# A change to a kernel

A Trainium2 kernel in Tile. Each change is traced through the code before it is run; then its result is given, and at the end why.

## The inputs

From the reference program:

~~~python
D_MODEL = 1024
BATCH = 1
SEQ = 1024
DEPTH = 1
ATT_HEADS = 16
ATT_HEAD_DIM = 64
KV_LATENT = 128
IDX_HEADS = 8
IDX_DIM = 64
TOPK_MAX = 256
Q_BLOCK = 128
REL_BUCKETS = 32
REL_MAX_DIST = 128
SSM_INNER = 2 * D_MODEL
SSM_HEAD_DIM = 64
SSM_HEADS = SSM_INNER // SSM_HEAD_DIM
SSM_GROUPS = 4
SSM_HEADS_PER_GROUP = SSM_HEADS // SSM_GROUPS
SSM_STATE = 128
SSM_CONV = 4
SSM_CHUNK = 128
SSM_XBC = SSM_INNER + 2 * SSM_GROUPS * SSM_STATE
FFN_DIM = 2816
FFN_CONV = 3
EPS = 1e-6
IN_SPLITS = (
    ATT_HEADS * ATT_HEAD_DIM,
    KV_LATENT,
    IDX_HEADS * IDX_DIM,
    IDX_DIM,
    IDX_HEADS,
    SSM_INNER,
    SSM_XBC,
    SSM_HEADS,
    D_MODEL,
    D_MODEL,
)
IN_COLS = sum(IN_SPLITS)
MEM_TOKENS = 256
ROPE_THETA = 10000.0
RMS_EPS = 1e-6
NEG_INF = -1e30
MLA_HEADS = 8
Q_LORA = 256
KV_LORA = 128
MLA_NOPE = 64
MLA_ROPE = 32
MLA_QK = MLA_NOPE + MLA_ROPE
MLA_V = 64
MLA_W = MLA_HEADS * MLA_V
DIFF_HEADS = 4
DIFF_D = 32
DIFF_V = 2 * DIFF_D
MEM_HEADS = 4
def setup_inputs(seed=0):
    out = dict(first_inputs(seed))
    for name, value in second_inputs(seed + 1).items():
        if name != "x":
            out[name + "_2"] = value
    return out
def setup_inputs(seed=0):
    import zlib
    import numpy as np
    out = dict(_drawn_inputs(seed))
    spreads = {}
    factors = {'kv_norm': 5.002,
     'conv_ssm_b': 6.474,
     'conv_ffn_b': 7.479,
     'norm_g_2': 8.0,
     'mla_q_norm_g_2': 8.0,
     'mla_kv_norm_g_2': 8.0,
     'mla_qn_g_2': 8.0,
     'mla_kn_g_2': 8.0,
     'diff_qn_g_2': 8.0,
     'diff_kn_g_2': 8.0,
     'diff_lambda_2': 3.97,
     'diff_subln_g_2': 8.0,
     'mem_norm_g_2': 8.0,
     'mem_qn_g_2': 8.0,
     'mem_kn_g_2': 8.0}
    for name, (base, spread) in spreads.items():
        noise = np.random.default_rng([zlib.crc32(name.encode()), seed]).standard_normal(out[name].shape)
        drawn = base * np.exp(spread * noise) if base else spread * noise
        out[name] = __import__('jax').numpy.asarray(drawn.astype(out[name].dtype))
    for name, factor in factors.items():
        out[name] = (out[name] * factor).astype(out[name].dtype)
    return out
~~~

## The kernel

This version passes the check below. Parts that the changes do not touch are left out, as marked.

~~~python
import math
import numpy as np
import concourse.bacc as bacc
import concourse.bass as bass
import concourse.tile as tile
from concourse import mybir
F32 = mybir.dt.float32
F32R = mybir.dt.float32r
BF16 = mybir.dt.bfloat16
F16 = mybir.dt.float16
I32 = mybir.dt.int32
AF = mybir.ActivationFunctionType
ALU = mybir.AluOpType
AX = mybir.AxisListType
PSUM = bass.MemoryType.PSUM
DRAM = bass.MemoryType.DRAM
S = 1024
NB = 8
NEG = -1e30
TOPK = 256
EPS = 1e-6
# ... lines 22 to 106 left out
class Build:
    def __init__(self, nc, tc, I, out, dbg=None, stop=None):
        self.nc, self.tc, self.I, self.out = nc, tc, I, out
        self.dbg = dbg or (lambda *a: None)
        self.stop = stop
    def slab(self, name, dt=F32, shape=(128, 1024)):
        return self.sp.tile(list(shape), dt, name=name, tag="slab")
    def t4(self, name, dt=F32, shape=(128, 1024)):
        return self.tp.tile(list(shape), dt, name=name, tag="t4")
    def t2(self, name, dt=F32, shape=(128, 512)):
        return self.tp.tile(list(shape), dt, name=name, tag="t2")
    def sm(self, name, n, dt=F32):
        return self.mp.tile([128, n], dt, name=name, tag=f"m{n}", bufs=2 if n >= 128 else 8)
    def acc(self, name="acc"):
        return self.pa.tile([128, 1024], F32, name=name, tag="acc")
    def b1(self, name="b1"):
        return self.pb.tile([128, 512], F32, name=name, tag="b1")
    def tt(self, o, a, b, op):
        return self.nc.vector.tensor_tensor(o, a, b, op)
    def ts(self, o, a, s1, op0, s2=None, op1=None):
        if op1 is None:
            return self.nc.vector.tensor_scalar(o, a, s1, None, op0)
        return self.nc.vector.tensor_scalar(o, a, s1, s2, op0, op1)
    def stt(self, o, a, s, b, op0, op1):
        return self.nc.vector.scalar_tensor_tensor(out=o, in0=a, scalar=s, in1=b, op0=op0, op1=op1)
    def act(self, o, a, fn, **k):
        return self.nc.scalar.activation(o, a, fn, **k)
    def split(self, src, hi, lo):
        self.nc.scalar.copy(hi, src)
        self.tt(lo, src, hi.bitcast(F32), ALU.subtract)
# ... lines 137 to 144 left out
    def mm(self, out, l, r, start, stop):
        self.nc.tensor.matmul(out, l, r, start=start, stop=stop)
# ... lines 147 to 163 left out
        for _ in range(3):
# ... lines 165 to 167 left out
    def stats(self, tiles, gains=None):
        out = [self.b1("st") for _ in range(2)]
        ssum, n = None, len(tiles)
        for k, t in enumerate(tiles):
            sq = self.t4("sq")
            self.act(sq, t, AF.Square, **({} if gains is None else dict(scale=gains[:, k:k + 1])))
            if ssum is None:
                ssum = sq
            elif k < n - 1:
                self.tt(ssum, ssum, sq, ALU.add)
        for b in range(NB):
            bs = slice(b * 128, b * 128 + 128)
            for i, x in enumerate((ssum, sq)):
                self.mm(out[b // 4][:, (b % 4) * 128:(b % 4) * 128 + 128], x[:, bs], self.ones, i == 0, i == 1)
        return out
    def mean(self, v, st, cnt, add=EPS):
        for i, ps in enumerate(st):
            self.ts(v[:, 4 * i:4 * i + 4], ps.rearrange("p (b x) -> p b x", x=128)[:, :, 0], 1.0 / cnt, ALU.mult, add, ALU.add)
    def row_bcast(self, r, nblk=NB):
        dg = self.t4("dg")
        d3 = dg.rearrange("p (b x) -> p b x", x=128)
        self.tt(d3[:, :nblk, :], self.ident.unsqueeze(1).to_broadcast([128, nblk, 128]),
                r.unsqueeze(2).to_broadcast([128, nblk, 128]), ALU.mult)
        out = []
        for t in range(0, nblk * 128, 512):
            m = min(512, nblk * 128 - t)
            ps = self.b1("rb")
            self.mm(ps[:, :m], self.ones, dg[:, t:t + m], True, True)
            out.append(ps)
        return out
    def scale_rows(self, dst, src, g, rb):
        for i, ps in enumerate(rb):
            self.stt(dst[:, i * 512:i * 512 + 512], src[:, i * 512:i * 512 + 512], g, ps, ALU.mult, ALU.mult)
    def norm_T(self, tiles, cnt=1024.0):
        v, r = self.sm("ms", 8), self.sm("rinv", 8)
        self.mean(v, self.stats(tiles), cnt)
        self.rsqrt(r, v, 8)
        return self.row_bcast(r)
    def run(self):
        nc, tc, I = self.nc, self.tc, self.I
        with tc.tile_pool(name="const", bufs=1) as self.cp, \
                tc.tile_pool(name="wts", bufs=2) as self.wp, \
                tc.tile_pool(name="slabs", bufs=self.NSLAB) as self.sp, \
                tc.tile_pool(name="t4p", bufs=5) as self.tp4, \
                tc.tile_pool(name="t2p", bufs=6) as self.tp2, \
                tc.tile_pool(name="small", bufs=3) as self.mp, \
                tc.tile_pool(name="dram", bufs=1, space=DRAM) as self.dp, \
                tc.tile_pool(name="pacc", bufs=2, space=PSUM) as self.pa, \
                tc.tile_pool(name="pb1", bufs=4, space=PSUM) as self.pb:
            self.load_consts()
            with tc.tile_pool(name="ph1", bufs=1) as self.cp:
                att = self.block1()
            if att is None:
                return
            with tc.tile_pool(name="ph2", bufs=1) as self.cp:
                self.consts2()
                with tc.tile_pool(name="ph1b", bufs=2) as self.fp:
                    self.ffn(att)
# ... lines 226 to 232 stand in the diff
    def t2(self, name, dt=F32, shape=(128, 512)):
        return self.tp2.tile(list(shape), dt, name=name, tag="t2")
    def cload(self, name, src, shape, dt=F32):
        t = self.cp.tile(list(shape), dt, name=name)
        self.nc.sync.dma_start(t, src)
        return t
    def load_consts(self):
        I, nc = self.I, self.nc
        with self.tc.high_priority():
            cm = self.cload("cm", I["c_mats"], (128, 7, 128))
        self.ident, self.ones, self.tri = cm[:, 0, :], cm[:, 1, :], cm[:, 2, :]
        self.sel127, self.cdiag, self.bones, self.flip = cm[:, 3, :], cm[:, 4, :], cm[:, 5, :], cm[:, 6, :]
        nm = self.cload("norms", I["norms"], (128, 56))
        self.g_mix, self.g_ffn, self.g_fin, self.g_2, self.g_mem, self.g_ssm = (
            nm[:, 0:8], nm[:, 8:16], nm[:, 16:24], nm[:, 24:32], nm[:, 32:40], nm[:, 40:56])
# ... lines 248 to 252 left out
    def block1(self):
        nc, tc, I = self.nc, self.tc, self.I
        xt = []
        with tc.high_priority():
# ... lines 257 to 269 left out
        hs, hf = [], []
# ... lines 271 to 302 left out
        ps = self.acc("ctp")
# ... lines 304 to 311 left out
        self.gD = {k: self.dp.tile([8, 128, 1024], F32, name=k + "D") for k in ("w_ga", "w_gs")}
        fill = [("w_ga", t) for t in range(8)] + [("w_gs", t) for t in range(8)]
# ... lines 314 to 321 left out
        sc = {}
# ... lines 323 to 346 left out
        mk = self.topk(sc)
# ... lines 348 to 381 left out
    def ffn(self, att):
        nc, I = self.nc, self.I
# ... lines 384 to 389 left out
        for t in range(8):
            a = self.dense(I["w_ao"][t], ah)
            th, ms = self.t4("gal"), self.t4("msl")
# ... lines 393 to 419 left out
        for gn in FFN_GROUPS:
            ac = []
            for t in range(t0, t0 + gn):
# ... lines 423 to 435 left out
                p = (self.slab("fah", F32R), self.slab("fal", F32R) if t >= t0 + 2 else
                     self.fp.tile([128, 1024], F32R, name="fal", tag="fx"))
# ... lines 438 to 443 left out
        self.x2 = x1
        for t in range(8):
            self.dbg(f"x2_{t}", x1[t])
    def spill_split(self, dram, t, a, scale=1.0):
        hi, lo = self.t4("sph", F32R), self.t4("spl", F32R)
        self.act(hi, a, AF.Copy, scale=scale)
# ... lines 450 to 457 left out
    def ssm_scalars(self, dtr, dtb, alog):
        nc = self.nc
        P = self.cp
        def T(n):
            return P.tile([128, 8, 32], F32, name=n)
# ... lines 463 to 467 left out
        self.act(e, e, AF.Exp, scale=-1.0)
# ... lines 469 to 482 left out
        ps = self.b1("acm")
# ... lines 484 to 514 left out
        self.act(o, a, AF.Identity, scale=w[:, j, 3:4], bias=self.cb[:, j:j + 1])
# ... lines 516 to 518 left out
        self.act(th, o, AF.Tanh, scale=0.5)
        self.stt(o, th, 1.0, o, ALU.add, ALU.mult)
        return o
    def ssm_group(self, g, hs):
        nc, I = self.nc, self.I
# ... lines 524 to 530 left out
        for c in range(NB):
# ... lines 532 to 535 left out
            s3 = sg.rearrange("p (h l) -> p h l", h=8)
# ... lines 537 to 590 left out
        sq = []
# ... lines 592 to 604 left out
    def topk(self, sc):
# ... lines 606 to 608 left out
        M = self.cp
        def T(n, dt=F32):
            return M.tile([128, 6], dt, name=n)
# ... lines 612 to 614 left out
        def count(i, b, scalar, op):
            nc.vector.tensor_scalar(jk[:, :nn[b]], sc[b][:, :nn[b]], scalar, 0.0, op, ALU.add,
                                    accum_out=cnt[:, i:i + 1])
# ... lines 618 to 636 left out
        mk = {}
# ... lines 638 to 645 left out
        for i, b in enumerate(bs):
# ... lines 647 to 655 left out
            mk[b] = m
            self.dbg(f"mk{b}", m)
        return mk
    def near_bias(self):
        nc, I = self.nc, self.I
        rbt = self.cp.tile([32, 16], F32, name="relb")
        nc.sync.dma_start(rbt, I["rel_bias"])
        oh = self.t2("oh")
        nc.sync.dma_start(oh[:32, :384], I["c_onehot"])
        ps = self.b1("rbp")
        self.mm(ps[:16, :384], rbt, oh[:32, :384], True, True)
        rs = self.t2("rbs")
        nc.scalar.copy(rs[:16, :256], ps[:16, :256])
        nc.vector.memset(rs[:16, 256:384], NEG)
        d = self.dp.tile([16, 384], F32, name="rbD")
        nc.sync.dma_start(d, rs[:16, :384])
        nearD = self.dp.tile([16, 128, 256], F32, name="nearD")
        for i in range(4):
            rv = self.t4("nearv")
            nc.sync.dma_start(rv, bass.AP(tensor=d.tensor, offset=d.offset + i * 4 * 384,
                                          ap=[[1, 128], [384, 4], [1, 256]]))
            t = self.t4("near")
            for e in range(2):
                ps = self.b1("nearp")
                self.mm(ps, self.flip, rv[:, e * 512:e * 512 + 512], True, True)
# ... lines 681 to 695 stand in the diff
        nc.sync.dma_start(ct, cTD)
        cT = (self.slab("cTh", F32R), self.slab("cTl", F32R))
        self.split(ct, *cT)
        att = [None] * 8
        sums = [None] * 8
        st = {}
        def values(hq):
            wvh, wvl = self.load_w(I["wuv"][:, hq * 256:hq * 256 + 256], 256)
            vs = []
            for s in range(4):
                ps = self.b1("vps")
                for b in range(2):
                    bs = slice((2 * s + b) * 128, (2 * s + b) * 128 + 128)
                    for i, (x, y) in enumerate(((cT[0], wvh), (cT[1], wvh), (cT[0], wvl))):
                        self.mm(ps[:, b * 256:b * 256 + 256], x[:, bs], y[:, :256], i == 0, i == 2)
                v = self.slab("vst", F32R, (128, 2, 4, 2, 64))
                self.vsplit(v, ps.rearrange("p (b h d) -> p b h d", b=2, h=4))
                vs.append(v)
            return vs
        def head(h):
            if h % 4 == 0:
                st["v"] = values(h // 4)
            if h % 2 == 0:
                st["w"] = self.load_w(I["wuk"][:, h * 128:h * 128 + 256], 256)
                sums[h // 2] = self.sm("sums1", 16)
# ... lines 721 to 723 left out
            for i, (w, c) in enumerate(((wkh, cT[0]), (wkh, cT[1]), (wkl, cT[0]))):
                for t in range(2):
                    self.mm(ps[:, t * 512:t * 512 + 512], w[:, (h % 2) * 128:(h % 2) * 128 + 128],
                            c[:, t * 512:t * 512 + 512], i == 0, i == 2)
            K = (self.slab("kkh", F32R), self.slab("kkl", F32R))
            self.split(ps, *K)
# ... lines 730 to 774 stand in the diff
        if r is None:
            r = self.sm("rsums", 16)
            nc.vector.reciprocal(r, sums)
        R = self.t4("Rb")
        nc.scalar.copy(R.rearrange("p (a d) -> p a d", d=64), r.unsqueeze(2).to_broadcast([128, 16, 64]))
        for hf in range(2):
            rb = self.b1("Rt")
            for b in range(4):
                nc.tensor.transpose(rb[:, b * 128:b * 128 + 128], R[:, (4 * hf + b) * 128:(4 * hf + b) * 128 + 128], self.ident)
            self.tt(A[:, hf * 512:hf * 512 + 512], A[:, hf * 512:hf * 512 + 512], rb, ALU.mult)
    def consts2(self):
        nc, I = self.nc, self.I
        gr = self.cload("g_rows", bcast(I["g_rows"], 128, [[1, 384]]), (128, 384))
        self.g_mq, self.g_mk = gr[:, 0:96], gr[:, 96:192]
        self.g_dq, self.g_dk = gr[:, 192:224], gr[:, 224:256]
# ... lines 790 to 793 left out
        self.ident_r = self.cp.tile([128, 128], F32R, name="ident_r")
        nc.scalar.copy(self.ident_r, self.ident)
        self.cmask = self.cp.tile([128, 1024], BF16, name="cmask")
        nc.vector.memset(self.cmask[:, :896], 0.0)
        self.ts(self.cmask[:, 896:], self.cdiag, 1.0, ALU.mult)
        pos = self.cload("pos", I["pos"], (128, 8), I32)
        inv = self.cload("inv", I["c_inv"], (128, 16))
        pf = self.cp.tile([128, 8], F32, name="posf")
# ... lines 802 to 805 left out
        self.ts(k, an, 1.0 / (2 * math.pi), ALU.mult, 12582912.0, ALU.add)
        self.ts(k, k, -12582912.0, ALU.add)
        c1 = 6.28125
        c2 = float(np.float32(np.round((2 * math.pi - c1) * 2 ** 22) / 2 ** 22))
        c3 = 2 * math.pi - c1 - c2
        self.stt(r, k, -c1, an, ALU.mult, ALU.add)
        self.stt(r, k, -c2, r, ALU.mult, ALU.add)
        self.stt(r, k, -c3, r, ALU.mult, ALU.add)
        self.ts(r, r, 3.1415925, ALU.min, -3.1415925, ALU.max)
        self.sin = self.cp.tile([128, 8, 16], F32, name="sinT")
        self.cos = self.cp.tile([128, 8, 16], F32, name="cosT")
        self.act(self.sin, r, AF.Sin)
        self.act(k, r, AF.Abs)
        self.ts(k, k, -1.0, ALU.mult, math.pi / 2, ALU.add)
        self.act(self.cos, k, AF.Sin)
        lv = self.t2("lamv", F32, (128, 4, 32))
        nc.sync.dma_start(lv, bcast(I["lam_v"], 128, [[32, 4], [1, 32]]))
        l4 = lv.rearrange("p (a b) d -> p a b d", b=2)
        pr = self.t2("lamp", F32, (128, 2, 32))
        self.tt(pr, l4[:, :, 0, :], l4[:, :, 1, :], ALU.mult)
        ls = self.sm("lams", 2)
        nc.vector.tensor_reduce(ls, pr, AX.X, ALU.add)
        self.act(ls, ls, AF.Exp)
        self.nlam = self.cp.tile([128, 1], F32, name="nlam")
        self.tt(self.nlam, ls[:, 1:2], ls[:, 0:1], ALU.subtract)
# ... lines 831 to 836 stand in the diff
        nc = self.nc
        sq = self.t4("hsq")
        q3 = sq[:, :nh * d].rearrange("p (h d) -> p h d", h=nh)
        self.act(q3, x3, AF.Square)
        v, r = self.sm("hv", nh), self.sm("hr", nh)
        nc.vector.tensor_reduce(v, q3, AX.X, ALU.add)
        self.ts(v, v, 1.0 / d, ALU.mult, EPS, ALU.add)
        self.rsqrt(r, v, nh)
        if scale != 1.0:
            self.ts(r, r, scale, ALU.mult)
        self.tt(x3, x3, r.unsqueeze(2).to_broadcast([128, nh, d]), ALU.mult)
        self.tt(x3, x3, g.unsqueeze(1).to_broadcast([128, nh, d]), ALU.mult)
    def rope(self, x4, b0, nb, nh, out=None):
        out = x4 if out is None else out
# ... lines 851 to 853 left out
        ta, tb = self.t2("ra"), self.t2("rb_")
        a4 = ta[:, :n].rearrange("p (b h d) -> p b h d", b=nb, h=nh)
        b4 = tb[:, :n].rearrange("p (b h d) -> p b h d", b=nb, h=nh)
        x1, x2 = x4[..., 0:16], x4[..., 16:32]
        self.tt(a4, x2, sn, ALU.mult)
# ... lines 859 to 863 left out
    def proj_tok(self, hs, srcs):
        accs = [self.acc("pt0"), self.acc("pt1")]
        for w in range(2):
            wh, wl = self.load_w(srcs[w])
            for b in range(NB):
                o = accs[b // 4][:, (b % 4) * 256:(b % 4) * 256 + 256]
                for kk in range(4):
                    xh, xl = hs[w * 4 + kk]
                    c = slice(kk * 256, kk * 256 + 256)
                    bs = slice(b * 128, b * 128 + 128)
                    for i, (x, y) in enumerate(((xh, wh), (xl, wh), (xh, wl))):
                        self.mm(o, x[:, bs], y[:, c], w == 0 and kk == 0 and i == 0 and b % 2 == 0,
                                w == 1 and kk == 3 and i == 2 and b % 2 == 1)
        outs = []
        for i, a in enumerate(accs):
            s = self.slab("ptk")
            self.tt(s.rearrange("p (b c) -> p b c", b=4), a.rearrange("p (b c) -> p b c", b=4),
                    self.r2[:, 4 * i:4 * i + 4].unsqueeze(2).to_broadcast([128, 4, 256]), ALU.mult)
            outs.append(s)
        return outs
    def softmax(self, ps, n, mask, sm, P=None):
        nc = self.nc
        P = self.slab("P2") if P is None else P
        nm = self.sm("nm2", 1)
        if mask:
            nc.vector.tensor_tensor_reduce(out=P[:, :n], in0=ps[:, :n], in1=self.cmask[:, 1024 - n:],
                                           scale=-1.0, scalar=-NEG, op0=ALU.add, op1=ALU.min, accum_out=nm)
            self.act(P[:, :n], P[:, :n], AF.Exp, scale=-1.0, bias=nm, accum_out=sm)
        else:
            nc.vector.tensor_reduce(nm, ps[:, :n], AX.X, ALU.max, negate=True)
            self.act(P[:, :n], ps[:, :n], AF.Exp, bias=nm, accum_out=sm)
        return P
    def scores(self, passes, b, n):
        ps = self.acc("s2")
        m = max(n, 256)
        for i, (q, k) in enumerate(passes):
            for t in range(0, m, 512):
# ... lines 901 to 945 stand in the diff
        self.nc.scalar.copy(t[r], o[q])
# ... lines 947 to 953 stand in the diff
        for k in range(8):
            hi, lo = self.slab("h3h", F32R), self.slab("h3l", F32R)
            self.act(hi, x2[k], AF.Copy, scale=self.gg[:, k:k + 1])
            self.stt(lo, x2[k], self.gg[:, k:k + 1], hi.bitcast(F32), ALU.mult, ALU.subtract)
# ... lines 958 to 975 stand in the diff
        self.qkD = self.dp.tile([8, 2, 96, 2, 1024], F32, name="qkD")
# ... lines 977 to 988 stand in the diff
        def z2(t):
            a = self.dense(I["w_z2"][t], hs)
            az, th = self.t4("z2a"), self.t4("z2t")
            self.tt(az, a, rb2, ALU.mult)
# ... lines 993 to 1004 stand in the diff
            prev.append((no, r))
            if len(prev) == 2:
                if fill:
                    fill.pop(0)()
                f, r = prev.pop(0)
                f(r)
        mq = self.proj_tok(hs, I["w_p2"][5])
        f, r = prev.pop(0)
        f(r)
        for s in mq:
            self.headnorm(s.rearrange("p (h d) -> p h d", d=64), 16, 64, self.g_eq, 0.125)
# ... lines 1016 to 1029 stand in the diff
        for t in order:
            y = self.t4("yl")
            nc.sync.dma_start(y, self.yD[t])
            p = (self.slab("yh", F32R), self.slab("yl", F32R))
            self.split(y, *p)
# ... lines 1035 to 1041 stand in the diff
            self.tt(x, x, a, ALU.add)
            nc.sync.dma_start(self.out[t * 128:t * 128 + 128, :], x)
    def spill_T(self, x, dst):
        for i in range(2):
            tp = self.acc("spT")
            for b in range(NB):
                nc_in = x[b // 4][:, (b % 4) * 256 + i * 128:(b % 4) * 256 + i * 128 + 128]
                self.nc.tensor.transpose(tp[:, b * 128:b * 128 + 128], nc_in, self.ident)
            hl = self.t4("spTh", F32R), self.t4("spTl", F32R)
            self.split(tp, *hl)
            for a in range(2):
                self.nc.sync.dma_start(dst[i][a], hl[a].bitcast(F32))
    def ystore(self, t, O):
        self.nc.sync.dma_start(self.yD[t], O)
        self.dbg(f"Y{t}", O)
    def zload(self, t):
        z = self.t4("zl")
        self.nc.sync.dma_start(z, self.zD[t])
        return z
    def mem_kv(self):
        nc, I = self.nc, self.I
        for k in range(8):
            m = self.t2("memt")
            nc.sync.dma_start(m[:, :256], I["memT"][k * 128:k * 128 + 128, :])
            self.act(m[:, :256], m[:, :256], AF.Square)
# ... lines 1067 to 1070 left out
        ps = self.b1("mst")
# ... lines 1072 to 1076 left out
        ms = [(self.slab("mh", F32R, (128, 4, 256)), self.slab("ml", F32R, (128, 4, 256))) for _ in range(2)]
# ... lines 1078 to 1097 left out
        self.mvs = self.slab("mvs", F32, (128, 2, 4, 64))
        nc.vector.tensor_copy(self.mvs.rearrange("p b h d -> p b (h d)"), kv[:, :, 256:512])
        kn = self.t2("mkn")
# ... lines 1101 to 1104 left out
        for h in range(4):
            K2 = self.t2("mk2", F32R, (128, 2, 2, 2, 64))
            src = kb4[:, :, h].to_broadcast([128, 2, 2, 64])
            nc.scalar.copy(K2[:, 0], src)
            self.tt(K2[:, 1], src, K2[:, 0].bitcast(F32), ALU.subtract)
            tp = self.pb.tile([128, 512], F32R, name="mkt", tag="b1")
# ... lines 1111 to 1114 left out
            nc.scalar.copy(self.mkT[h // 2][:, h % 2], tp.bitcast(F32))
    def mem_units(self):
        nc = self.nc
        st = {}
        def head(h):
            if h % 2 == 0:
                st["s", h // 2] = self.sm("sums3", 16)
            qT = self.slab("mqT", F32R)
# ... lines 1123 to 1149 stand in the diff
        self.ystore(t, O)
    def diff_norm(self, x, g, sc):
        for s in range(2):
            self.headnorm(x[s].rearrange("p (h d) -> p h d", d=32), 32, 32, g, sc)
            self.rope(x[s].rearrange("p (b h d) -> p b h d", b=4, h=8), 4 * s, 4, 8)
    def diff_units(self, vs):
        nc = self.nc
        st = {}
        def stacked(i, m):
            T = self.slab("dT", F32R)
            r0 = (m % 4) * 32
            src = self.dD[i, m // 4, :, r0:r0 + 32, :]
            for e in range(2):
                for a in range(2):
# ... lines 1164 to 1192 stand in the diff
            r0 = self.sm("r0i", 16)
            nc.vector.reciprocal(r0, st["r", h // 2])
            sq = self.t4("dsq")
            self.act(sq, O, AF.Square)
            v, r_ = self.sm("dv_", 16), self.sm("dr_", 16)
            ps = self.b1("dss")
            for b in range(NB):
                self.mm(ps[:, 2 * b:2 * b + 2], sq[:, b * 128:b * 128 + 128], self.bones[:, 0:128:64], b == 0, b == 7)
            self.ts(v, ps[:, 0:16], 1.0 / 64, ALU.mult)
            self.tt(v, v, r0, ALU.mult)
            self.tt(v, v, r0, ALU.mult)
            self.ts(v, v, EPS, ALU.add)
            self.rsqrt(r_, v, 16)
            self.tt(r_, r_, r0, ALU.mult)
# ... lines 1207 to 1213 stand in the diff
        sq = self.t4("cks")
        v, r = self.sm("ckv", 8), self.sm("ckr", 8)
        s3 = sq.rearrange("p (b d) -> p b d", b=8)
        for s in range(2):
            self.act(s3[:, 4 * s:4 * s + 4], kv_[s][:, :, 0:128], AF.Square)
        nc.vector.tensor_reduce(v, s3, AX.X, ALU.add)
        self.ts(v, v, 1.0 / 128, ALU.mult, EPS, ALU.add)
# ... lines 1221 to 1225 left out
        for b in range(NB):
            nc.tensor.transpose(tp[:, b * 128:b * 128 + 128], kv_[b // 4][:, b % 4, 0:128], self.ident)
        kT = (self.slab("ckh", F32R), self.slab("ckl", F32R))
        self.act(kT[0], tp, AF.Copy, scale=self.kvn2)
        self.stt(kT[1], tp, self.kvn2, kT[0].bitcast(F32), ALU.mult, ALU.subtract)
        kr = self.cp.tile([128, 8, 32], F32, name="kr")
        krs = self.cp.tile([128, 8], F32, name="krs")
        krq = self.t2("krq", F32, (128, 8, 32))
        for s in range(2):
            nc.vector.tensor_copy(kr[:, 4 * s:4 * s + 4], kv_[s][:, :, 128:160])
        self.act(krq, kr, AF.Square)
# ... lines 1237 to 1239 left out
        sq = self.t4("cqs")
# ... lines 1241 to 1249 left out
        qT = []
# ... lines 1251 to 1260 left out
    def mla_heads(self, half):
        nc, I = self.nc, self.I
        qT, kT, kr, krs = self.lat
        ws = {}
        def products(bb):
# ... lines 1266 to 1276 left out
            K = self.slab("mlk", F32, (128, 2, 384))
            vs = self.t2("mlv", F32, (128, 2, 4, 64))
            for e in range(2):
# ... lines 1280 to 1291 left out
                p3 = pk.rearrange("p (h d) -> p h d", h=4)
# ... lines 1293 to 1296 left out
        def norms(bb, q, K):
# ... lines 1298 to 1303 left out
            sq = self.t2("ksq", F32, (128, 8, 64))
# ... lines 1305 to 1307 left out
            v2 = v.rearrange("p (b h) -> p b h", b=2)
# ... lines 1309 to 1315 left out
            for h in range(4):
                tp = self.b1("mlt")
                for i, x in enumerate((q4, k4)):
                    for e in range(2):
                        nc.tensor.transpose(tp[:96, (2 * i + e) * 128:(2 * i + e) * 128 + 128], x[:, e, h, :], self.ident)
                hl = self.t2("mlth", F32R), self.t2("mltl", F32R)
                self.split(tp[:96], hl[0][:96], hl[1][:96])
                for i in range(2):
                    nc.sync.dma_start(self.qkD[half * 4 + h, i, :, :, bb * 256:bb * 256 + 256],
                                      hl[i][:96].rearrange("p (a c) -> p a c", a=2).bitcast(F32))
        return [(lambda bb=bb: products(bb), lambda r, bb=bb: norms(bb, *r)) for bb in range(4)]
    def mla_units(self):
        nc = self.nc
        st = {}
        def head(h):
            if h % 4 == 0:
                st["v"] = []
                for s in range(2):
                    v = self.slab("mlvl", F32, (128, 4, 4, 64))
                    nc.sync.dma_start(v, self.vD[h // 4, :, 4 * s:4 * s + 4])
                    st["v"].append(v)
            if h % 2 == 0:
                st["s", h // 2] = self.sm("sums2", 16)
            TT = []
            for i in range(2):
                p = (self.slab("mlth", F32R), self.slab("mltl", F32R))
                for e in range(2):
# ... lines 1343 to 1369 stand in the diff
def kernel(**inputs):
    from concourse.bass_utils import run_bass_kernel_spmd
    a = {k: np.asarray(v) for k, v in inputs.items()}
    f = layout(a)
    nc = bacc.Bacc("TRN2", target_bir_lowering=False, num_devices=1)
    I = {k: nc.dram_tensor(k, v.shape, mybir.dt.from_np(v.dtype), kind="ExternalInput").ap() for k, v in f.items()}
# ... lines 1376 to 1378 left out
    return np.ascontiguousarray(r.results[0]["outT"].T)[None]
~~~

## The check

Each version is built for the chip and then run in the instruction-level simulator with its race detector on. The run must end, and the outputs must be finite and agree with the reference within bounds. A version can fail by a data race, a semaphore race, a deadlock, NaN or inf, wrong values, a read of memory that it has not written, or a refusal by the build. The simulator fills memory that was never written with NaN and refuses most reads of bytes that still belong to an earlier tile. Tile gives a tile its slot at its first write; tiles of one tag take their slots in the order in which the code first writes them, while other ready work may be reordered; a deadlock over slots is found when the kernel is built. The race detector takes semaphore waits and drains, with what follows from them, as order. Queue order serves between TensorE's matmuls and transposes, except in the row-tile case below; on another engine it does not order a compute instruction's write after an earlier compute instruction's read, whatever the distance. It also counts as data races, when nothing orders them, two engines on one PSUM bank and 32-partition quadrant, reads included; two matmuls from different row tiles of one tiling mode into one bank and quadrant; and two Pool instructions in which different Q7 cores both read or both write the same 16 partitions, the cores being counted from each operand's start partition. A wait on an engine's compute instruction covers its earlier compute instructions. Most reads of SBUF or PSUM bytes last written under another tensor's name are refused, padding included.

## Change 1, to the kernel above

~~~diff
--- before.py
+++ after.py
@@ -226,7 +226,9 @@
                 if self.stop:
                     return
                 with tc.tile_pool(name="ph2b", bufs=1) as self.fp:
-                    self.block2()
+                    self.project2()
+                with tc.tile_pool(name="ph2c", bufs=4) as self.fp:
+                    self.mix2()
     NSLAB = 32
     def t4(self, name, dt=F32, shape=(128, 1024)):
         return self.tp4.tile(list(shape), dt, name=name, tag="t4")
@@ -681,15 +683,27 @@
                 nc.scalar.copy(t[:, e * 512:e * 512 + 512], ps)
             nc.sync.dma_start(nearD[4 * i:4 * i + 4].rearrange("h p k -> p h k"), t.rearrange("p (h k) -> p h k", h=4))
         return nearD
-    def pipeline(self, units):
-        prev = None
+    @staticmethod
+    def merge(*lists):
+        out, pos, done = [], [0] * len(lists), [0.0] * len(lists)
+        total = [sum(c for c, _ in l) or 1.0 for l in lists]
+        while True:
+            left = [i for i, l in enumerate(lists) if pos[i] < len(l)]
+            if not left:
+                return out
+            i = min(left, key=lambda i: done[i] / total[i])
+            out.append(lists[i][pos[i]])
+            done[i] += lists[i][pos[i]][0]
+            pos[i] += 1
+    def chain(self, units):
+        out, prev = [], []
         for sc, ou in units:
-            r = sc()
-            if prev is not None:
-                with self.tc.high_priority():
-                    prev[0](prev[1])
-            prev = (ou, r)
-        prev[0](prev[1])
+            out += self.merge(prev, sc)
+            prev = ou
+        return out + prev
+    def steps(self, l):
+        for _, f in l:
+            f()
     def attention1(self, cTD, nearD, mk):
         nc, I = self.nc, self.I
         ct = self.t4("ctl")
@@ -730,45 +744,44 @@
             near = self.t4("near1", F32, (128, 256))
             nc.sync.dma_start(near, nearD[h])
             return q, K, near, st["v"]
-        def scores(h, g):
-            if g == 0:
+        def score(h, g, Ps, b):
+            if b == 0:
                 st[h] = head(h)
             q, K, near, vs = st[h]
             s3 = sums[h // 2].rearrange("p (b e) -> p b e", e=2)
-            Ps = []
-            for b in range(4 * g, 4 * g + 4):
-                n = 128 * (b + 1)
-                nfar = max(0, n - 256)
-                nr = near
-                if b >= 2:
-                    nr = self.t4("nearm", F32, (128, 256))
-                    nc.gpsimd.tensor_tensor(nr, near, mk[b][:, nfar:n], ALU.add)
-                ps = self.scores([(q, K[0]), (q, K[1])], b, n)
-                P = self.slab("P1")
-                nm = self.sm("nm", 2)
-                if nfar:
-                    nc.vector.tensor_tensor_reduce(
-                        out=P[:, :nfar], in0=ps[:, :nfar], in1=mk[b][:, :nfar], scale=-1.0,
-                        scalar=-NEG, op0=ALU.add, op1=ALU.min, accum_out=nm[:, 0:1])
+            n = 128 * (b + 1)
+            nfar = max(0, n - 256)
+            nr = near
+            if b >= 2:
+                nr = self.t4("nearm", F32, (128, 256))
+                nc.gpsimd.tensor_tensor(nr, near, mk[b][:, nfar:n], ALU.add)
+            ps = self.scores([(q, K[0]), (q, K[1])], b, n)
+            P = self.slab("P1")
+            nm = self.sm("nm", 2)
+            if nfar:
                 nc.vector.tensor_tensor_reduce(
-                    out=P[:, nfar:n], in0=ps[:, nfar:n], in1=nr[:, 256 - (n - nfar):], scale=-1.0,
-                    scalar=nm[:, 0:1] if nfar else -NEG, op0=ALU.add, op1=ALU.min,
-                    accum_out=nm[:, 1:2])
-                self.act(P[:, :n], P[:, :n], AF.Exp, scale=-1.0, bias=nm[:, 1:2], accum_out=s3[:, b, h % 2:h % 2 + 1])
-                Ps.append(P)
-            return Ps
-        def output(h, g, Ps):
-            vs = st[h][3]
+                    out=P[:, :nfar], in0=ps[:, :nfar], in1=mk[b][:, :nfar], scale=-1.0,
+                    scalar=-NEG, op0=ALU.add, op1=ALU.min, accum_out=nm[:, 0:1])
+            nc.vector.tensor_tensor_reduce(
+                out=P[:, nfar:n], in0=ps[:, nfar:n], in1=nr[:, 256 - (n - nfar):], scale=-1.0,
+                scalar=nm[:, 0:1] if nfar else -NEG, op0=ALU.add, op1=ALU.min,
+                accum_out=nm[:, 1:2])
+            self.act(P[:, :n], P[:, :n], AF.Exp, scale=-1.0, bias=nm[:, 1:2], accum_out=s3[:, b, h % 2:h % 2 + 1])
+            Ps.append(P)
+        def finish(h, g, o):
             t = h // 2
             if h % 2 == 0 and g == 0:
                 att[t] = self.slab("att")
-            o = self.pv(Ps, g, lambda j: vs[j // 2][:, j % 2, h % 4].rearrange("p a d -> p (a d)"))
             self.fold(att[t][:, g * 512:g * 512 + 512], o, h % 2)
             if h % 2 == 1 and g == 1:
                 self.div_rows(att[t], sums[t])
                 self.dbg(f"att{t}", att[t])
-        self.pipeline([(lambda h=h, g=g: scores(h, g), lambda Ps, h=h, g=g: output(h, g, Ps))
-                       for h in range(16) for g in range(2)])
+        def unit(h, g):
+            Ps = []
+            return ([(b + 1, lambda b=b: score(h, g, Ps, b)) for b in range(4 * g, 4 * g + 4)],
+                    self.pv_split(Ps, g, lambda j: st[h][3][j // 2][:, j % 2, h % 4].rearrange("p a d -> p (a d)"),
+                                  lambda o: finish(h, g, o)))
+        self.steps(self.chain([unit(h, g) for h in range(16) for g in range(2)]))
         return att
     def div_rows(self, A, sums, r=None):
         nc = self.nc
@@ -831,6 +844,9 @@
         self.ts(self.nlam, self.nlam, -LAM_INIT, ALU.add)
         self.gg = self.cp.tile([128, 8], F32, name="gg")
         self.tt(self.gg, self.g_fin, self.g_2, ALU.mult)
+        self.g2 = self.cp.tile([128, 8, 2], F32, name="g2")
+        nc.vector.memset(self.g2, 1.0)
+        self.tt(self.g2[:, :, 1], self.g_fin, self.g_fin, ALU.mult)
         self.subg = self.cp.tile([128, 1], F32, name="subg")
         self.ts(self.subg, self.subln, 0.5 * (1.0 - LAM_INIT), ALU.mult)
     def headnorm(self, x3, nh, d, g, scale):
@@ -901,45 +917,50 @@
                 w = max(min(512, m - t), 256)
                 self.mm(ps[:, t:t + w], q[:, b * 128:b * 128 + 128], k[:, t:t + w], i == 0, i == len(passes) - 1)
         return ps
-    def pv(self, Ps, g, vst, causal=True, nkb=None):
-        nc = self.nc
-        o = self.b1("pv")
+    def pv_steps(self, Ps, g, mult, fin, evac, causal=True, nkb=None):
         nkb = 4 * g + 4 if causal else nkb
-        for j in range(nkb):
+        st = {}
+        def step(j):
+            if j == 0:
+                st["o"] = self.b1("pv")
+            o = st["o"]
             first = max(0, j - 4 * g) if causal else 0
             pt = self.b1("pt2")
             for i in range(first, 4):
-                nc.tensor.transpose(pt[:, i * 128:i * 128 + 128], Ps[i][:, j * 128:j * 128 + 128], self.ident)
+                self.nc.tensor.transpose(pt[:, i * 128:i * 128 + 128], Ps[i][:, j * 128:j * 128 + 128], self.ident)
+            c = slice(first * 128, 512)
+            mult(o, j, evac(j, pt, c, first == 3), c, j == 0, j == nkb - 1)
+            if j == nkb - 1:
+                fin(o)
+        return [(4.0 - (max(0, j - 4 * g) if causal else 0), lambda j=j: step(j)) for j in range(nkb)]
+    def pv_split(self, Ps, g, vst, fin):
+        def evac(j, pt, c, narrow):
+            if narrow:
+                pf = self.t2("pf")
+                self.nc.scalar.copy(pf[:, c], pt[:, c])
+                return [pf]
+            p = self.t2("ph2", F32R), self.t2("pl2", F32R)
+            self.split(pt[:, c], p[0][:, c], p[1][:, c])
+            return p
+        def mult(o, j, ps, c, first, last):
             v = vst(j)
-            c = slice(first * 128, 512)
-            if first == 3:
-                pf = self.t2("pf")
-                nc.scalar.copy(pf[:, c], pt[:, c])
-                self.mm(o[:, c], v.bitcast(F32), pf[:, c], False, j == nkb - 1)
-                continue
-            ph, pl = self.t2("ph2", F32R), self.t2("pl2", F32R)
-            self.split(pt[:, c], ph[:, c], pl[:, c])
-            self.mm(o[:, c], v, ph[:, c], j == 0, False)
-            self.mm(o[:, c], v, pl[:, c], False, j == nkb - 1)
-        return o
-    def pv32(self, dst, Ps, g, vst, e, causal=True, nkb=None, alt=2):
-        nc = self.nc
-        o = self.b1("pv")
+            if len(ps) == 1:
+                v = v.bitcast(F32)
+            for i, p in enumerate(ps):
+                self.mm(o[:, c], v, p[:, c], first and i == 0, last and i == len(ps) - 1)
+        return self.pv_steps(Ps, g, mult, fin, evac)
+    def pv32(self, Ps, g, vst, e, fin, causal=True, nkb=None, dve=()):
         r = slice(e * 64, e * 64 + 64)
-        nkb = 4 * g + 4 if causal else nkb
-        for j in range(nkb):
-            first = max(0, j - 4 * g) if causal else 0
-            pt = self.b1("pt2")
-            for i in range(first, 4):
-                nc.tensor.transpose(pt[:, i * 128:i * 128 + 128], Ps[i][:, j * 128:j * 128 + 128], self.ident)
-            c = slice(first * 128, 512)
+        def evac(j, pt, c, narrow):
             pf = self.t2("pf")
-            if alt and j % alt == alt - 1:
-                nc.vector.tensor_copy(pf[:, c], pt[:, c])
+            if j in dve:
+                self.nc.vector.tensor_copy(pf[:, c], pt[:, c])
             else:
-                nc.scalar.copy(pf[:, c], pt[:, c])
-            self.mm(o[r, c], vst(j), pf[:, c], j == 0, j == nkb - 1)
-        return o[r]
+                self.nc.scalar.copy(pf[:, c], pt[:, c])
+            return pf
+        def mult(o, j, pf, c, first, last):
+            self.mm(o[r, c], vst(j), pf[:, c], first, last)
+        return self.pv_steps(Ps, g, mult, lambda o: fin(o[r]), evac, causal, nkb)
     def fold(self, dst, o, e):
         t = self.t2("fold")
         r, q = slice(e * 64, e * 64 + 64), slice(64 - e * 64, 128 - e * 64)
@@ -947,7 +968,7 @@
         self.tt(dst[r], o[r], t[r], ALU.add)
     def vsplit(self, dst, src):
         self.split(src, dst[..., 0, :], dst[..., 1, :])
-    def block2(self):
+    def project2(self):
         nc, I = self.nc, self.I
         x2 = self.x2
         hs = []
@@ -958,18 +979,26 @@
             hs.append((hi, lo))
         r1, r2 = self.cp.tile([128, 8], F32, name="r1"), self.cp.tile([128, 8], F32, name="r2")
         v1, v2 = self.sm("v1", 8), self.sm("v2", 8)
-        self.mean(v1, self.stats(x2), 1024)
-        self.mean(v2, self.stats(x2, self.g_fin), 1024, 0.0)
+        ps = self.b1("st")
+        for k in range(8):
+            sq = self.t4("sq")
+            self.act(sq, x2[k], AF.Square)
+            for b in range(NB):
+                self.mm(ps[:, 2 * b:2 * b + 2], sq[:, b * 128:b * 128 + 128], self.g2[:, k, :],
+                        k == 0 and b == 0, k == 7 and b == NB - 1)
+        p3 = ps[:, 0:16].rearrange("p (b m) -> p b m", m=2)
+        self.ts(v1, p3[:, :, 0], 1.0 / 1024, ALU.mult, EPS, ALU.add)
+        self.ts(v2, p3[:, :, 1], 1.0 / 1024, ALU.mult)
         self.rsqrt(r1, v1, 8)
         self.tt(v2, v2, r1, ALU.mult)
         self.tt(v2, v2, r1, ALU.mult)
         self.ts(v2, v2, EPS, ALU.add)
         self.rsqrt(r2, v2, 8)
         self.tt(r2, r1, r2, ALU.mult)
-        self.r2 = r2
-        xfD = self.dp.tile([8, 128, 1024], F32, name="xfD")
+        self.r1, self.r2 = r1, r2
+        self.xfD = self.dp.tile([8, 128, 1024], F32, name="xfD")
         for k in range(8):
-            nc.sync.dma_start(xfD[k], x2[k])
+            nc.sync.dma_start(self.xfD[k], x2[k])
         self.wkv = self.fp.tile([128, 2, 2, 512], F32R, name="wkv")
         self.zD = self.dp.tile([8, 128, 1024], F32, name="zD")
         self.yD = self.dp.tile([8, 128, 1024], F32, name="yD")
@@ -977,12 +1006,8 @@
         self.vD = self.dp.tile([2, 128, 8, 4, 64], F32, name="vD")
         self.dD = self.dp.tile([2, 2, 2, 128, 1024], F32, name="dD")
         self.mD = self.dp.tile([2, 2, 128, 1024], F32, name="mD")
-        dq = self.proj_tok(hs, I["w_p2"][2])
-        dk = self.proj_tok(hs, I["w_p2"][3])
         ck = self.proj_tok(hs, I["w_p2"][1])
-        self.diff_norm(dq, self.g_dq, 1.0 / math.sqrt(32))
         cq = self.proj_tok(hs, I["w_p2"][0])
-        self.diff_norm(dk, self.g_dk, 1.0)
         rb2 = self.slab("rb2")
         for i, ps in enumerate(self.row_bcast(r2)):
             nc.scalar.copy(rb2[:, i * 512:i * 512 + 512], ps)
@@ -993,12 +1018,14 @@
             self.act(th, az, AF.Tanh, scale=0.5)
             self.stt(th, th, 1.0, az, ALU.add, ALU.mult)
             nc.sync.dma_start(self.zD[t], th)
+        self.mla_latents(cq, ck)
+        dq = self.proj_tok(hs, I["w_p2"][2])
+        dk = self.proj_tok(hs, I["w_p2"][3])
+        self.diff_norm(dq, self.g_dq, 1.0 / math.sqrt(32))
         self.spill_T(dq, [self.dD[0, i] for i in range(2)])
-        z2(0)
-        self.mla_latents(cq, ck)
-        z2(1)
+        self.diff_norm(dk, self.g_dk, 1.0)
         self.spill_T(dk, [self.dD[1, i] for i in range(2)])
-        fill = [lambda t=t: z2(t) for t in range(2, 8)]
+        fill = [lambda t=t: z2(t) for t in range(8)]
         prev = []
         for pr, no in self.mla_heads(0) + self.mla_heads(1):
             r = pr()
@@ -1016,14 +1043,13 @@
         self.mem_kv()
         dv = self.proj_tok(hs, I["w_p2"][4])
         self.spill_T(mq, [self.mD[i] for i in range(2)])
-        D = self.diff_units([x.rearrange("p (b h d) -> p b h d", b=4, h=4) for x in dv])
-        M = self.mla_units()
-        units = self.mem_units()
-        for i in range(8):
-            units += M[2 * i:2 * i + 2] + D[i:i + 1]
-        self.pipeline(units)
+        self.dv = [x.rearrange("p (b h d) -> p b h d", b=4, h=4) for x in dv]
+    def mix2(self):
+        nc, I = self.nc, self.I
+        D = self.chain(self.mem_units() + self.diff_units(self.dv))
+        self.steps(self.merge(self.chain(self.mla_units()), D))
         rb1 = self.slab("rb1")
-        for i, ps in enumerate(self.row_bcast(r1)):
+        for i, ps in enumerate(self.row_bcast(self.r1)):
             nc.scalar.copy(rb1[:, i * 512:i * 512 + 512], ps)
         ys = [None] * 8
         order = (6, 7, 4, 5, 0, 1, 2, 3)
@@ -1035,7 +1061,7 @@
             ys[t] = p
         for t in range(8):
             x = self.slab("xo")
-            nc.sync.dma_start(x, xfD[t])
+            nc.sync.dma_start(x, self.xfD[t])
             self.stt(x, x, self.g_fin[:, t:t + 1], rb1, ALU.mult, ALU.mult)
             self.dbg(f"xf{t}", x)
             a = self.dense(I["w_o2"][t], ys, order=order)
@@ -1123,27 +1149,30 @@
             r0 = (h % 2) * 64
             nc.sync.dma_start(qT.bitcast(F32), self.mD[h // 2, :, r0:r0 + 64, :])
             return qT
-        def scores(h, g):
-            if g == 0:
+        def score(h, g, Ps, b):
+            if b == 0:
                 st[h] = head(h)
+            if b == 4 * g:
+                P = self.slab("Pm", F32, (128, 4, 256))
+                Ps += [P[:, i] for i in range(4)]
             qT, kT = st[h], self.mkT[h // 2][:, h % 2]
             s3 = st["s", h // 2].rearrange("p (b e) -> p b e", e=2)
-            P = self.slab("Pm", F32, (128, 4, 256))
-            for b in range(4 * g, 4 * g + 4):
-                ps = self.b1("ms")
-                for i in range(2):
-                    self.mm(ps[:, :256], qT[:, b * 128:b * 128 + 128], kT[:, i * 256:i * 256 + 256], i == 0, i == 1)
-                self.softmax(ps, 256, False, s3[:, b, h % 2:h % 2 + 1], P[:, b % 4])
-            return [P[:, i] for i in range(4)]
-        def output(h, g, Ps):
+            ps = self.b1("ms")
+            for i in range(2):
+                self.mm(ps[:, :256], qT[:, b * 128:b * 128 + 128], kT[:, i * 256:i * 256 + 256], i == 0, i == 1)
+            self.softmax(ps, 256, False, s3[:, b, h % 2:h % 2 + 1], Ps[b % 4])
+        def finish(h, g, o):
             if h % 2 == 0 and g == 0:
                 st["O", h // 2] = self.slab("Ymem")
             O = st["O", h // 2]
-            o = self.pv32(O, Ps, g, lambda j: self.mvs[:, j, h], h % 2, False, 2)
             nc.scalar.copy(O[(h % 2) * 64:(h % 2) * 64 + 64, g * 512:g * 512 + 512], o)
             if h % 2 == 1 and g == 1:
                 self.gated(6 + h // 2, O, st["s", h // 2])
-        return [(lambda h=h, g=g: scores(h, g), lambda Ps, h=h, g=g: output(h, g, Ps)) for h in range(4) for g in range(2)]
+        def unit(h, g):
+            Ps = []
+            return ([(2, lambda b=b: score(h, g, Ps, b)) for b in range(4 * g, 4 * g + 4)],
+                    self.pv32(Ps, g, lambda j: self.mvs[:, j, h], h % 2, lambda o: finish(h, g, o), False, 2))
+        return [unit(h, g) for h in range(4) for g in range(2)]
     def gated(self, t, O, sums):
         self.stt(O, O, 0.5, self.zload(t), ALU.mult, ALU.mult)
         self.div_rows(O, sums)
@@ -1164,29 +1193,25 @@
                     o = (2 * a + e if i == 0 else 2 * e + a) * 32
                     nc.sync.dma_start(T[o:o + 32].bitcast(F32), src[a])
             return T
-        def scores(h, g):
-            if g == 0:
+        def score(h, g, Ps, b):
+            if b == 0:
                 st[h] = [(stacked(0, 2 * h + m), stacked(1, 2 * h + m)) for m in range(2)]
                 if h % 2 == 0:
                     st["r", h // 2] = self.sm("r0", 16)
             T = st[h]
             r03 = st["r", h // 2].rearrange("p (b e) -> p b e", e=2)
-            Ps = []
-            for b in range(4 * g, 4 * g + 4):
-                n = 128 * (b + 1)
-                s0, s1, rho = r03[:, b, h % 2:h % 2 + 1], self.sm("s1", 1), self.sm("rho", 1)
-                P0 = self.softmax(self.scores([T[0]], b, n), n, True, s0)
-                P1 = self.softmax(self.scores([T[1]], b, n), n, True, s1, self.t4("Pd"))
-                nc.vector.reciprocal(s1, s1)
-                self.stt(rho, s0, self.nlam, s1, ALU.mult, ALU.mult)
-                self.stt(P0[:, :n], P1[:, :n], rho, P0[:, :n], ALU.mult, ALU.add)
-                Ps.append(P0)
-            return Ps
-        def output(h, g, Ps):
+            n = 128 * (b + 1)
+            s0, s1, rho = r03[:, b, h % 2:h % 2 + 1], self.sm("s1", 1), self.sm("rho", 1)
+            P0 = self.softmax(self.scores([T[0]], b, n), n, True, s0)
+            P1 = self.softmax(self.scores([T[1]], b, n), n, True, s1, self.t4("Pd"))
+            nc.vector.reciprocal(s1, s1)
+            self.stt(rho, s0, self.nlam, s1, ALU.mult, ALU.mult)
+            self.stt(P0[:, :n], P1[:, :n], rho, P0[:, :n], ALU.mult, ALU.add)
+            Ps.append(P0)
+        def finish(h, g, o):
             if h % 2 == 0 and g == 0:
                 st["O", h // 2] = self.slab("Ydiff")
             O = st["O", h // 2]
-            o = self.pv32(O, Ps, g, lambda j: vs[j // 4][:, j % 4, h], h % 2, alt=0)
             nc.scalar.copy(O[(h % 2) * 64:(h % 2) * 64 + 64, g * 512:g * 512 + 512], o)
             if not (h % 2 == 1 and g == 1):
                 return
@@ -1207,7 +1232,11 @@
             self.stt(O, O, self.subg, self.zload(4 + h // 2), ALU.mult, ALU.mult)
             self.div_rows(O, None, r_)
             self.ystore(4 + h // 2, O)
-        return [(lambda h=h, g=g: scores(h, g), lambda Ps, h=h, g=g: output(h, g, Ps)) for h in range(4) for g in range(2)]
+        def unit(h, g):
+            Ps = []
+            return ([(b + 1, lambda b=b: score(h, g, Ps, b)) for b in range(4 * g, 4 * g + 4)],
+                    self.pv32(Ps, g, lambda j: vs[j // 4][:, j % 4, h], h % 2, lambda o: finish(h, g, o)))
+        return [unit(h, g) for h in range(4) for g in range(2)]
     def mla_latents(self, cq, ck):
         nc = self.nc
         kv_ = [s.rearrange("p (b d) -> p b d", b=4) for s in ck]
@@ -1343,27 +1372,28 @@
                     nc.sync.dma_start(p[e][:96].bitcast(F32), self.qkD[h, e, :, i, :])
                 TT.append((p[0][:96], p[1][:96]))
             return TT, st["v"]
-        def scores(h, g):
-            if g == 0:
+        def score(h, g, Ps, b):
+            if b == 0:
                 st[h] = head(h)
             (qh, ql), (kh, kl) = st[h][0]
             s3 = st["s", h // 2].rearrange("p (b e) -> p b e", e=2)
-            Ps = []
-            for b in range(4 * g, 4 * g + 4):
-                n = 128 * (b + 1)
-                ps = self.scores([(qh, kh), (qh, kl), (ql, kh)], b, n)
-                Ps.append(self.softmax(ps, n, True, s3[:, b, h % 2:h % 2 + 1]))
-            return Ps
-        def output(h, g, Ps):
-            vs = st[h][1]
+            n = 128 * (b + 1)
+            ps = self.scores([(qh, kh), (qh, kl), (ql, kh)], b, n)
+            P = self.fp.tile([128, 512], F32, name="Ph", tag="half") if g == 0 else None
+            Ps.append(self.softmax(ps, n, True, s3[:, b, h % 2:h % 2 + 1], P))
+        def finish(h, g, o):
             if h % 2 == 0 and g == 0:
                 st["O", h // 2] = self.slab("Ymla")
             O = st["O", h // 2]
-            o = self.pv32(O, Ps, g, lambda j: vs[j // 4][:, j % 4, h % 4], h % 2)
             nc.scalar.copy(O[(h % 2) * 64:(h % 2) * 64 + 64, g * 512:g * 512 + 512], o)
             if h % 2 == 1 and g == 1:
                 self.gated(h // 2, O, st["s", h // 2])
-        return [(lambda h=h, g=g: scores(h, g), lambda Ps, h=h, g=g: output(h, g, Ps)) for h in range(8) for g in range(2)]
+        def unit(h, g):
+            Ps = []
+            return ([(b + 1, lambda b=b: score(h, g, Ps, b)) for b in range(4 * g, 4 * g + 4)],
+                    self.pv32(Ps, g, lambda j: st[h][1][j // 4][:, j % 4, h % 4], h % 2, lambda o: finish(h, g, o),
+                              dve=(1, 3, 5)))
+        return [unit(h, g) for h in range(8) for g in range(2)]
 def program(nc, I, out, dbg=None, stop=None):
     with tile.TileContext(nc, schedule_with_timeline_sim=True) as tc:
         Build(nc, tc, I, out, dbg, stop).run()
~~~

### Trace

1. The diff, hunk by hunk.
 - `run`: `block2` becomes `project2` inside pool `ph2b` (bufs=1) and `mix2` inside `ph2c` (bufs=4).
 - `pipeline` is replaced by `merge`, `chain` and `steps`.
 - `attention1`: scores become one step per block `b`. The output becomes `pv_split` steps plus `finish`. Tags include slab, t4, t2, m2, acc and b1.
 - `consts2`: new const tile `g2` [128,8,2].
 - `pv`/`pv32` become `pv_steps`, `pv_split` and `pv32`. One b1 tile `pv` now stays open over several steps.
 - `project2` statistics: one b1 bank, two columns per block, accumulated over k.
 - `project2` order: `mla_latents` goes before the diff projections. `z2(0)` and `z2(1)` move into `fill`, now 8 entries.
 - `mix2`: two chains merged; `self.dv`, `self.r1` and `self.xfD` carry values over.
 - `mem_units`, `diff_units`, `mla_units`: stepwise; MLA with g=0 uses `Ph`, tag `half`, [128,512] F32.

2. Pools. `ph2b` shows `wkv`, 2·2·512·4 = 8192 bytes. `ph2c` shows `Ph`, 4·512·4 = 8192 bytes. The `self.fp` pool of `project2` is closed before `mix2` opens its own. Does `mix2` read anything from it? `wkv` belongs to the projections. `mvs` is a slab, `r1` is in `self.cp`, and `dv` are slabs. The allocation of `mkT` is in a left-out line and cannot be settled. Growth elsewhere is `g2`, 64 bytes of data.

3. `merge` and `chain`. The first unit has `prev = []`, whose total falls to 1.0, so only its scores come out. Each later unit gives `merge(prev, sc)`. With both fractions at 0.0, `min` takes index 0, so a pv step of the previous unit leads. Is a P block read before it is scored? All of `prev`'s scores were emitted in the preceding merge, and both levels of merging keep each list's order. Closed.

4. Closures. `unit(h, g)` binds h, g and one list `Ps`; the lambdas bind `b=b` and `j=j`. `st[h] = head(h)` runs at `b == 0`, which exists only for g=0, before g=1 of that head. `st["v"]` is rebound to a new list at h=4, while `st[3]` keeps the old one. `Ps += [...]` in mem extends the caller's list in place. Closed.

5. pv arithmetic. For g=0, j=0..3 gives first = 0,1,2,3. For g=1, j=0..7 gives first = 0,0,0,0,0,1,2,3. Start is set only at j=0, where c is 0:512. Stop falls at j = nkb-1, where first=3 and the split form has a single operand `pf` with `v.bitcast(F32)`. Mem passes `False, 2`, so nkb=2 with full width. Row slice r and its column tile are as before. Two `pv` tiles can be open at once, one per chain, each in its own bank, since every b1 tile fills 2 KiB. With one `pt2`, `ms`, `dss` or `Rt` at a time, the four b1 slots suffice in code order.

6. Statistics. `self.mm(ps[:, 2*b:2*b+2], sq[...], self.g2[:, k, :], k == 0 and b == 0, ...)`. The start clears the written bits of the bank. At k=0, b=1..7 find clear bits in columns 2..15 and overwrite; k=1..7 accumulate. The Trainium skill's PSUM page allows this idiom for disjoint columns. `g2` is memset to 1.0, and column 1 is then g_fin². v1 gets EPS and v2 none, as in the removed lines. All 16 columns read are written. Closed.

7. Slab slots in `mix2`, at the MLA h=3 to 4 boundary: TT 4, P 4, old and new v 4, Ymla 1 = 13. Diff: T 4, P0 4+4, Ydiff 1, dv 2 = 15. The sum is 28 of 32. The mem part (mqT, two Pm, Ymem, mvs, and `mkT` if it is in slabs) is smaller than the diff part. `half`: the four tiles of (h,0) are consumed during the scores of (h,1), before (h+1,0) writes four new ones; 4 of 4. No deadlock appears.

8. Small tag m16, bufs 8. At diff `finish(1,1)` the next `r0` already exists, so r0 counts 2. Diff progress there is about 282 of 416, so MLA stands near 390 of 576, between its pair changes at 262–298 and 406–442. One sums2 is live. That makes 3, plus r0i, dv_, dr_ and whatever `rsqrt` takes (left out). Nothing printed exceeds 8.

9. The z tiles. Who writes all of `zD`? Only `z2(t)`, through `nc.sync.dma_start(self.zD[t], th)`. Before the change, `z2(0)` and `z2(1)` ran directly and `fill` held t=2..7, six entries. Now `fill = [lambda t=t: z2(t) for t in range(8)]` holds eight, and both direct calls are gone.

10. The drain of `fill`, by hand. `mla_heads` returns one pair for each `bb in range(4)`, so the loop runs 4+4 = 8 trips.
 - Trip 1: `prev` has length 1, no pop.
 - Trip 2: length 2, `fill.pop(0)()` runs `z2(0)`, and `prev` returns to 1.
 - Trip 5: `z2(3)`.
 - Trip 8: `z2(6)`.
 That is seven pops. Six entries fitted under seven pops, with `if fill:` covering the surplus; eight do not.

11. Is the remainder flushed later? After the loop come `mq = self.proj_tok(...)`, `f, r = prev.pop(0)`, `f(r)`, the headnorm of `mq`, `self.mem_kv()`, `dv`, `spill_T(mq, ...)` and `self.dv = ...`. All of these are printed, and none touches `fill`, which is a local of `project2`. `mix2` contains no `z2` either. `z2(7)` never runs, so `self.zD[7]`, 128×1024 F32, has no writer.

12. Is `zD[7]` read? Mem units run h=0..3. At h=3, g=1, `finish` calls `self.gated(6 + h // 2, ...)` with 6+1 = 7. `gated` calls `self.zload(7)`, whose `dma_start(z, self.zD[t])` reads the missing block. The `stt` then multiplies O by it, `ystore(7, O)` stores it, and output matmuls consume it through `ys[7]`. The read happens on every schedule. `zD` is a fresh DRAM tile allocated once in `project2`, so no other path supplies its eighth block.

13. Other z consumers: MLA reads `zload(0..3)`, diff `zload(4)` and `zload(5)`, mem first `zload(6)`. All were written by the seven pops. `z2` reads `hs` and `rb2`, which still exist in the loop.

14. Remaining moves. `spill_T(dq)` follows its `diff_norm`, and `dk` likewise. `xfD` is written in `project2` and read in `mix2` through `self.xfD`, same tile. `dD`, `mD`, `qkD` and `vD` are allocated before their spills. Nothing here fails.

15. Weighing. The accumulation, closures and slot counts close on the printed lines. The certain fault is the eighth `z2` left in `fill`: seven pops against eight entries, then `zload(7)` reads a DRAM block that nothing wrote. The first event is that unwritten read. The NaN fill makes non-finite values its consequence, so the NaN class is the nearest alternative label. The forecast is a failure by reading never-written memory.

Verdict before the run: it reads memory that it has not written, or goes out of bounds (chance of passing: 3 in 100).

### Result

The version produced NaN or inf.

~~~text
NonfiniteError: zD_17996 has 131072 nan elements, 100%
~~~

## Trying a fix

Steps 9 to 12 found this fault. The message's 131072 nan elements, 100%, are the 128×1024 values of one `zD` block, which fits `zload(7)` exactly. The missing `z2(7)` must run while `hs` and `rb2` live, so `fill` is drained right after the loop.

~~~diff
--- before.py
+++ after.py
@@ -1036,4 +1036,6 @@
                 f, r = prev.pop(0)
                 f(r)
+        for z in fill:
+            z()
         mq = self.proj_tok(hs, I["w_p2"][5])
         f, r = prev.pop(0)
~~~

Seven pops plus one drained call write all eight blocks of `zD`. `z2(7)` needs only two t4 tiles and what `dense` takes, and `rb2` ends before `mq` takes its slabs, so slot order should hold. The remaining risk is a later fault in the merged MLA and diff steps, which the NaN stop hid, or a changed schedule. The accumulation and slot counts there close on the printed lines, so a pass is likely. Chance of passing: 88 in 100.

The patched version passed the check.

The run confirms that with the drain loop this version meets every check; the patched version was not run on a chip. The patch cures the fault: `z2(7)` now runs. It takes back no part of the change and gives up only the interleaving of that one call with the `mla_heads` trips. Popping `fill` outside the `len(prev) == 2` test would also give eight pops. The reported size fits any block of `zD`; the missing writer singles out the eighth.

## Why change 1 failed

The rule comes from the check's text: memory that was never written is filled with NaN. A queue drained by a loop needs as many pops as entries, or a flush before its last result is read. Before the change, two direct calls and a queue of six stayed within the pops, with `if fill:` covering the spare one.

By the code, a chip would be harmed too: the gate of output block 7 would be whatever DRAM held, giving wrong results (not run).

The trace in hindsight. The cause was right, but the class was not: the forecast was a read of never-written memory, and the result was NaN. Steps 9 to 12 decided it. Step 15 misses in "The forecast is a failure by reading never-written memory"; it had named NaN as the nearest alternative. Recounting confirms the 8 trips, the seven pops and the totals 416 and 576. The pass of the patched version settles the slot doubts of steps 7 and 8 and the unseen `mkT` allocation of step 2, as far as the check reaches, since it shares those lines. Steps 2 and 8 rested partly on left-out lines.

To carry over. When direct calls are moved into a queue that a loop drains, count the pops against the new length and look for a flush after the loop. Then find the reader of the last entry's output.
